# A change to a kernel

A Trainium2 kernel in raw Bass. Each change is traced through the code before it is run; then its result is given, and at the end why.

## The inputs

From the reference program:

~~~python
D_MODEL = 2048
BATCH = 1
SEQ = 256
DEPTH = 1
DEC_BATCH = 8
DEC_SEQ = 4
PAST_LEN = 2048
PAGE_SIZE = 128
RET_HEADS = 4
RET_DK = 256
RET_DV = 512
RET_CHUNK = 128
ROPE_BASE = 10000.0
RET_QK = RET_HEADS * RET_DK
RET_V = RET_HEADS * RET_DV
RWKV_HEADS = 16
RWKV_N = 64
RWKV_W = RWKV_HEADS * RWKV_N
DECAY_LORA = 64
AAA_LORA = 64
GATE_LORA = 160
SHIFT_W = 3 * RWKV_W + DECAY_LORA + AAA_LORA + GATE_LORA
D_FF = 5632
NORM_EPS = 1e-6
GN_EPS_RET = 1e-6
GN_EPS_RWKV = 64e-5
PROJ_W = 2 * RET_QK + 2 * RET_V + SHIFT_W + 2 * D_MODEL
Z_SPLITS = (RET_QK, 2 * RET_QK, 2 * RET_QK + RET_V, 2 * RET_QK + 2 * RET_V,
            2 * RET_QK + 2 * RET_V + SHIFT_W, 2 * RET_QK + 2 * RET_V + SHIFT_W + D_MODEL)
S_SPLITS = (RWKV_W, 2 * RWKV_W, 3 * RWKV_W, 3 * RWKV_W + DECAY_LORA, 3 * RWKV_W + DECAY_LORA + AAA_LORA)
kernel_name = "retention_rwkv7_gated_macaron_step"
_drawn_inputs = setup_inputs
def setup_inputs(seed: int = 0) -> dict:
    key = jax.random.key(seed)
    ks = jax.random.split(key, 32)
    f32 = jnp.float32
    L = DEPTH
    D = D_MODEL
    def nrm(k, shape, s):
        return jax.random.normal(k, shape, f32) * s
    return {
        "x_prompt": nrm(ks[0], (BATCH, SEQ, D), 1.0),
        "x_sample": nrm(ks[1], (DEC_BATCH, DEC_SEQ, D), 1.0),
        "state_ret": nrm(ks[2], (L, DEC_BATCH, RET_HEADS, RET_DK, RET_DV), 0.3),
        "state_rwkv": nrm(ks[3], (L, DEC_BATCH, RWKV_HEADS, RWKV_N, RWKV_N), 0.3),
        "state_shift": nrm(ks[4], (L, DEC_BATCH, SHIFT_W), 1.0),
        "norm_ffn1": 1.0 + nrm(ks[5], (L, D), 0.05),
        "ffn1_w_gu": nrm(ks[6], (L, D, 2 * D_FF), D ** -0.5),
        "ffn1_w_down": nrm(ks[7], (L, D_FF, D), D_FF ** -0.5),
        "norm_mix": 1.0 + nrm(ks[8], (L, D), 0.05),
        "w_in": nrm(ks[9], (L, D, PROJ_W), D ** -0.5),
        "w_ret_o": nrm(ks[10], (L, RET_V, D), RET_V ** -0.5),
        "rwkv_mu": jax.random.uniform(ks[11], (L, SHIFT_W), f32),
        "rwkv_w0": jax.random.uniform(ks[12], (L, RWKV_W), f32, -4.0, 0.0),
        "rwkv_w_up": nrm(ks[13], (L, DECAY_LORA, RWKV_W), 0.5 * DECAY_LORA ** -0.5),
        "rwkv_a0": nrm(ks[14], (L, RWKV_W), 0.5),
        "rwkv_a_up": nrm(ks[15], (L, AAA_LORA, RWKV_W), AAA_LORA ** -0.5),
        "rwkv_g_up": nrm(ks[16], (L, GATE_LORA, RWKV_W), GATE_LORA ** -0.5),
        "rwkv_k_k": 0.85 + nrm(ks[17], (L, RWKV_W), 0.05),
        "rwkv_k_a": 1.0 + nrm(ks[18], (L, RWKV_W), 0.05),
        "rwkv_r_k": nrm(ks[19], (L, RWKV_HEADS, RWKV_N), 0.1),
        "rwkv_ln_w": 1.0 + nrm(ks[20], (L, RWKV_W), 0.05),
        "rwkv_ln_b": nrm(ks[21], (L, RWKV_W), 0.01),
        "w_rwkv_o": nrm(ks[22], (L, RWKV_W, D), RWKV_W ** -0.5),
        "w_out": nrm(ks[23], (L, D, D), D ** -0.5),
        "norm_ffn2": 1.0 + nrm(ks[24], (L, D), 0.05),
        "ffn2_w_gu": nrm(ks[25], (L, D, 2 * D_FF), D ** -0.5),
        "ffn2_w_down": nrm(ks[26], (L, D_FF, D), D_FF ** -0.5),
        "norm_final": 1.0 + nrm(ks[27], (D,), 0.05),
    }
def setup_inputs(seed=0):
    import zlib
    import numpy as np
    out = dict(_drawn_inputs(seed))
    spreads = {}
    factors = {'rwkv_ln_w': 4.606, 'rwkv_ln_b': 25.687, 'norm_ffn2': 3.068}
    for name, (base, spread) in spreads.items():
        noise = np.random.default_rng([zlib.crc32(name.encode()), seed]).standard_normal(out[name].shape)
        drawn = base * np.exp(spread * noise) if base else spread * noise
        out[name] = __import__('jax').numpy.asarray(drawn.astype(out[name].dtype))
    for name, factor in factors.items():
        out[name] = (out[name] * factor).astype(out[name].dtype)
    return out
~~~

## The kernel

This version passes the check below. Parts that the changes do not touch are left out, as marked.

~~~python
from contextlib import ExitStack
import numpy as np
import concourse.bass as bass
from concourse import mybir
F32, F32R = mybir.dt.float32, mybir.dt.float32r
ALU, ACT = mybir.AluOpType, mybir.ActivationFunctionType
P = 128
D = 2048
KT = D // P
FF = 5632
HALF = FF // 2
HT = HALF // P
SEQ, SB, ST = 256, 8, 4
NS = SB * ST
T = SEQ + NS
RH, DK, DV = 4, 256, 512
# ... lines 17 to 19 left out
N = 64
# ... lines 21 to 33 left out
LEVELS = (2, 4, 8, 16, 32)
SLOTS = 4
LOADS, MIX_LOADS = 5, 8
# ... lines 37 to 39 left out
RET_PE = ("v_turned", "k_turned", "scores", "kv0", "kv1", "o_prompt") + tuple(
    f"kv_s{b}{e}" for b in range(SB) for e in "eo") + ("o_sample_turned", "norm")
RET_ACT = ("v_out", "k_out", "state0", "state1", "o_prompt_out", "o_sample_out", "squared", "root")
RET_DVE = ("v_parts", "q_owned", "masked", "k_parts", "k_owned", "o_sample_back", "done")
RW_PE = ("lora", "kk_sum", "turned", "bonus", "prod_b", "prod_k", "prod_s", "x1") + tuple(
    f"{w}{s}" for s in LEVELS for w in ("y", "d")) + ("nv", "gh") + (
    "upd0", "u1", "upd1", "u2", "upd2", "u3", "upd3", "u_s", "u_s_turned", "upd_s", "out", "mean", "var")
RW_ACT = ("gates", "square", "exps", "root", "turned_out", "eye") + tuple(f"y_out{s}" for s in LEVELS) + (
    "nv_out", "h_out", "us_out", "y_prompt_out", "y_square", "y_root")
RW_DVE = ("summed", "kk_max", "abk", "rk", "bonus", "masked_b", "masked_k", "masked_s", "x1") + tuple(
# ... lines 50 to 57 stand in the diff
    ("nv", 1.5), ("gh", 1.5), ("upd0", 1.5), ("u1", 1), ("upd1", 1.5), ("u2", 1), ("upd2", 1.5), ("u3", 1),
    ("upd3", 1.5), ("u_s", 1), ("u_s_turned", 2.5), ("out", 1.5), ("mean", 2.5), ("var", 2))
GAPS = tuple(("ret_" + n, w) for n, w in RET_GAPS) + tuple((f"rw{q}_" + n, w) for q in range(2) for n, w in RW_GAPS)
# ... lines 61 to 69 left out
def build(nc, d):
    with ExitStack() as ctx:
        place = [-(-nc.sbuf_base // 32) * 32]
        def sb(name, shape, dt=F32, at=None):
            size = int(np.prod(shape[1:])) * 4
            offset = place[0] if at is None else at
            if at is None:
                place[0] += -(-size // 32) * 32
            return nc.alloc_sbuf_tensor_at("sb_" + name, list(shape), dt, offset=offset)
        def sem(name):
            return ctx.enter_context(nc.semaphore(name))
        psum = ctx.enter_context(nc.psum_tensor("psum", [P, 8, 512], F32))
# ... lines 82 to 85 left out
        h_lo = sb("h_lo", [P, KT, T], F32R)
        mean_w = sb("mean_w", [P, P])
        head_w = sb("head_w", [P, P])
# ... lines 89 to 94 stand in the diff
        g_lo = sb("g_lo", [P, HT, T], F32R)
# ... lines 96 to 101 stand in the diff
        o_ret = sb("o_ret", [P, RH * VT, T])
        o_rw = sb("o_rw", [P, PAIRS, T])
        mix = place[0]
# ... lines 105 to 113 left out
        own = sb("own", [3 * NS, SB])
# ... lines 115 to 123 left out
        o_s = sb("o_s", [NS, DV], at=v_tok_at)
        r_scale = sb("r_scale", [P, T], at=v_tok_at + 4 * DV)
# ... lines 126 to 131 left out
        scores = sb("scores", [P, 384 + NS])
# ... lines 133 to 157 left out
        tok_s = sb("tok_s", [NS, 4, P])
# ... lines 159 to 163 left out
        ub = sb("ub", [NS, SB, P], at=own_at)
        vb = sb("vb", [NS, SB, P], at=own_at + 4 * SB * P)
# ... lines 166 to 170 left out
        nv = sb("nv", [P, 3, P], at=ym_at)
        stt = sb("stt", [P, P], at=ym_at + 12 * P)
# ... lines 173 to 177 left out
        gm = sb("gm", [P, 3, P])
# ... lines 179 to 181 left out
        um_s = sb("um_s", [NS, P])
# ... lines 183 to 186 left out
        gate_z = sb("gate_z", [P, 2, 2, T], at=zs_at)
        place[0] = mix
        or_hi = sb("or_hi", [P, RH * VT, T], F32R)
        or_lo = sb("or_lo", [P, RH * VT, T], F32R)
# ... lines 191 to 195 left out
        m_hi = sb("m_hi", [P, KT, T], F32R, at=mg_at)
        m_lo = sb("m_lo", [P, KT, T], F32R, at=mg_at + 4 * KT * T)
        gate_m = sb("gate_m", [P, 2, 2, T], at=mix + 12 * KT * T)
        prod_m = sb("prod_m", [P, 2, T], at=mix + 12 * KT * T + 16 * T)
        assert max(ffn_end, ret_end, rw_end, mix + 12 * KT * T + 24 * T) <= nc.sbuf_usable_end
        raw_landed = [sem("raw_landed0"), sem("raw_landed1")]
        hi_made, lo_made = sem("hi_made"), sem("lo_made")
        used = sem("used")
# ... lines 204 to 212 stand in the diff
        merged, merged_hi, merged_lo = sem("merged"), sem("merged_hi"), sem("merged_lo")
        o_hi, o_lo = sem("o_hi"), sem("o_lo")
        lora_shifted, lora_made = sem("lora_shifted"), sem("lora_made")
        last_made, last_sent = sem("last_made"), sem("last_sent")
        ret_pe, ret_act, ret_dve = sem("ret_pe"), sem("ret_act"), sem("ret_dve")
        rw_pe, rw_act, rw_dve, rw_pool = sem("rw_pe"), sem("rw_act"), sem("rw_dve"), sem("rw_pool")
        rc_landed = sem("rc_landed")
        pp_landed = [sem("pp_landed0"), sem("pp_landed1")]
        zs_used = sem("zs_used")
        gate_z_made = sem("gate_z_made")
        gate_z_sent = [sem("gate_z_sent0"), sem("gate_z_sent1")]
        gate_back = [sem("gate_back0"), sem("gate_back1")]
        s_landed = [sem(f"s_landed{i}") for i in range(SLOTS)]
        s_sent = [sem(f"s_sent{i}") for i in range(SLOTS)]
        s_new = sem("s_new")
        rp_sent = sem("rp_sent")
        wp_sent = [sem("wp_sent0"), sem("wp_sent1")]
        ws_sent = [sem("ws_sent0"), sem("ws_sent1")]
        stored = sem("stored")
        parted = sem("parted")
        def at(steps, name, unit):
            return unit * len(steps) + (steps.index(name) + 1)
        def is_first(i):
            return isinstance(i, int) and i == 0
        def wait(eng, s, value):
            if not (isinstance(value, int) and value <= 0):
                eng.wait_ge(s, value)
# ... lines 240 to 247 left out
            def do(self, ins, wait=True):
                ins.then_inc(self.s, 1)
                self.n += 1
                if wait:
                    self.eng.wait_ge(self.s, self.base + self.n)
# ... lines 253 to 285 left out
        def units_free_of_rwkv(eng, i):
            eng.wait_ge(rw_dve, i * (2 * len(RW_DVE)) + 2 * len(RW_DVE))
            for s in wp_sent:
                eng.wait_ge(s, i * 32 + 32)
        def mixing_over(eng):
            units_free_of_rwkv(eng, RH - 1)
            for s in ws_sent:
                eng.wait_ge(s, RH * 16)
            for s in gate_z_sent:
                eng.wait_ge(s, 8 * GATE_PAIRS)
            eng.wait_ge(last_sent, 16 * (RH + 1))
# ... lines 297 to 303 left out
        def mixed_in(eng, i):
            for s in range(2):
                eng.wait_ge(psum_free[s], i * 5 + (mix_ph[1] // 2 + 5))
# ... lines 307 to 355 left out
        def _(pe):
# ... lines 357 to 360 left out
            def pair(i, ph, j, g, nblk, nk, hi, lo, widths=(P, P), ready=None):
# ... lines 362 to 365 left out
                for jj in range(j, j + nblk):
# ... lines 367 to 369 left out
                    for _ in range(per):
# ... lines 371 to 376 left out
                                      hi[:, k, :], lo[:, k, :], k == 0, k == nk - 1)
                        col += w
# ... lines 379 to 388 stand in the diff
            def feed(n):
                norm(2 * n)
                for f in range(2):
# ... lines 392 to 396 left out
                    done = (2 * n + f) * (HT // 2)
                    def down(i):
                        pair(i, down_ph, 0, 0, 4, HT, g_hi, g_lo,
                             ready=(lambda k: (hidden_lo, done + k // 2 + 1)) if is_first(i) else None)
# ... lines 401 to 403 left out
            norm(1)
# ... lines 405 to 427 left out
            def retention(h, weave):
                def step(mm):
                    mm.then_inc(ret_pe, 1)
# ... lines 431 to 437 stand in the diff
                for m in range(VT):
                    for n in range(3):
# ... lines 440 to 446 left out
                after(ret_act, RET_ACT, "v_out")
                after(ret_dve, RET_DVE, "v_parts")
# ... lines 449 to 463 left out
                after(ret_act, RET_ACT, "k_out")
# ... lines 465 to 470 left out
                after(ret_dve, RET_DVE, "masked")
                for m in range(VT):
                    out = psum[:, 4 + m // 2, (m % 2) * SEQ:(m % 2 + 1) * SEQ]
                    pe.matmul(out, v_tok[:, 0, m * P:(m + 1) * P], scores[:, 0:SEQ], start=(m % 2 == 0), stop=False,
                              skip_group_check=True)
                    mm = pe.matmul(out[:, P:SEQ], v_tok[:, 1, m * P:(m + 1) * P], scores[:, SEQ:384], start=False,
# ... lines 477 to 479 left out
                after(ret_dve, RET_DVE, "q_owned")
                after(ret_act, RET_ACT, "state0")
                pe.sem_inc(parted, 1)
                pe.matmul(psum[0:NS, 6, :], scores[0:NS, 384:384 + NS], v_tok_s[:, :], start=True, stop=False)
                after(ret_act, RET_ACT, "state1")
                after(ret_act, RET_ACT, "o_prompt_out")
                after(ret_dve, RET_DVE, "k_owned")
                for bb in range(SB):
                    slot = bb % SLOTS
                    pe.wait_ge(s_landed[slot], h * (16 * SB // SLOTS) + 16 * (bb // SLOTS + 1))
                    for e in range(2):
                        mm = pe.matmul(psum[0:NS, 6, :], q_own[:, e, bb, :], s_ret[:, slot, e, :],
                                       start=False, stop=(bb == SB - 1 and e == 1))
                    for e in range(2):
                        u = 2 * bb + e
                        if u >= 3:
# ... lines 496 to 501 stand in the diff
                for m in range(VT):
                    mm = transpose(psum[:, 6, m * NS:(m + 1) * NS], o_s[:, m * P:(m + 1) * P], NS)
                step(mm)
                weave("ret_o_sample_turned")
                after(ret_act, RET_ACT, "squared")
                for m in range(VT):
                    mm = pe.matmul(psum[:, 7, 0:T], mean_w[:, :], o_sq[:, m, :], start=(m == 0), stop=(m == VT - 1))
                step(mm)
                weave("ret_norm")
            def rwkv(p, q, weave):
                pp, rkv, s0 = pp2[:, q], rkv2[:, q], s0_2[:, q]
                gap = f"rw{q}_"
                def step(mm):
# ... lines 515 to 521 stand in the diff
                pe.matmul(psum[:, 6, 0:T], pp[:, P:2 * P], lora[:, 1, :], start=True, stop=False)
                step(pe.matmul(psum[:, 6, 0:T], pp[0:GATE1, 2 * P:3 * P], lora[0:GATE1, 2, :], start=False, stop=True))
                weave(gap + "lora")
                after(rw_act, RW_ACT, "square")
# ... lines 526 to 528 left out
                after(rw_dve, RW_DVE, "abk")
# ... lines 530 to 536 left out
                after(rw_dve, RW_DVE, "rk")
                step(pe.matmul(psum[:, 7, 0:T], head_w[:, :], rk[:, :], start=True, stop=True))
                weave(gap + "turned")
                after(rw_act, RW_ACT, "turned_out")
                for n, s in enumerate((bc, kc)):
                    if n:
                        after(rw_dve, RW_DVE, "bonus")
                    for hd in range(2):
                        r = slice(64 * hd, 64 * hd + 64)
                        for tt in range(2):
                            cols = slice(tt * P, (tt + 1) * P)
# ... lines 548 to 551 left out
                after(rw_dve, RW_DVE, "masked_b")
                pe.sem_inc(parted, 1)
                for hd in range(2):
                    r = slice(64 * hd, 64 * hd + 64)
# ... lines 556 to 561 left out
                after(rw_dve, RW_DVE, "masked_s")
                after(rw_act, RW_ACT, "eye")
# ... lines 564 to 622 left out
                for c in range(4):
                    tt, off = divmod(c * CH, P)
                    r = slice(off, off + CH)
                    if c == 0:
                        after(rw_dve, RW_DVE, "g_out")
                        after(rw_act, RW_ACT, "h_out")
                    else:
                        after(rw_dve, RW_DVE, f"s{c}")
                        step(pe.matmul(psum[r, 4, 0:P], hT[:, tt, r], st[:, c - 1, :], start=True, stop=True))
                        weave(gap + f"u{c}")
                        after(rw_dve, RW_DVE, f"u{c}")
# ... lines 634 to 636 left out
                for bb in range(SB):
                    for hd in range(2):
                        v = slice(64 * hd, 64 * hd + 64)
                        mm = pe.matmul(psum[v, 5, bb * 8:bb * 8 + 8], s0[v, bb, :], hr[v, :, bb * ST:(bb + 1) * ST],
# ... lines 641 to 643 left out
                after(rw_act, RW_ACT, "us_out")
                step(transpose(psum[0:NS, 6, 0:P], us[:, 0, :]))
                weave(gap + "u_s_turned")
                after(rw_dve, RW_DVE, "ub")
                for t in range(2):
                    bs = slice(4 * t, 4 * t + 4)
                    pe.matmul(psum[:, 4 + t, :], tok_s[:, 1, :], ub[:, bs, :], start=True, stop=False)
                    mm = pe.matmul(psum[:, 4 + t, :], tok_s[:, 2, :], vb[:, bs, :], start=False, stop=True)
                step(mm)
                after(rw_dve, RW_DVE, "s4")
                for tt in range(2):
                    for hd in range(2):
                        v = slice(64 * hd, 64 * hd + 64)
# ... lines 657 to 663 left out
                for hd in range(2):
                    v = slice(64 * hd, 64 * hd + 64)
                    pe.matmul(psum[v, 7, SEQ:T], tok_s[:, 3, v], ms[:, 2 * hd + 1, 1, :], start=False, stop=False,
                              skip_group_check=True)
                    mm = pe.matmul(psum[v, 7, SEQ:T], um_s[:, v], ms[:, 2 * hd, 1, :], start=False, stop=True,
# ... lines 669 to 671 left out
                after(rw_dve, RW_DVE, "y")
                step(pe.matmul(psum[:, 6, 0:T], head_w[:, :], ysb, start=True, stop=True))
                weave(gap + "mean")
                after(rw_act, RW_ACT, "y_square")
                step(pe.matmul(psum[:, 4, 0:T], head_w[:, :], ksq[:, :], start=True, stop=True))
                weave(gap + "var")
            pe.wait_ge(lora_made, 1)
            pe.wait_ge(mix_loaded, 16 * MIX_LOADS)
# ... lines 680 to 686 stand in the diff
                units_of(i, Weave(MIX_BLOCKS, lambda n, q: quarter(i, (*next_ph, MIX_BLOCKS, MIX_PAIRS), n, q)))
            units_of(RH - 1, Weave(GATE_BLOCKS, lambda n, q: quarter(0, (*gates_ph, GATE_BLOCKS, GATE_PAIRS), n, q)))
            pe.wait_ge(o_lo, RH * VT)
# ... lines 690 to 692 left out
            pe.wait_ge(o_lo, RH * VT + PAIRS)
# ... lines 694 to 701 left out
            norm(3)
        @block.scalar
        def _(act):
            ch = Chain(act, act_chain)
            def split(n, first, cols=BLK):
                slot = first % 2
                act.wait_ge(raw_landed[slot], n * 8 + 16 * (first // 2 + 1))
# ... lines 709 to 726 stand in the diff
                    (b, g), (bd, _) = ffn[n][f]
                    done = (2 * n + f) * (HT // 2)
                    gates = done
                    def hidden_part(i):
                        act.wait_ge(hidden, i + (done + 1))
                        act.activation(g_hi[:, bass.ds(i * 2, 2), :], prod[:, :, :], ACT.Copy).then_inc(hidden_hi, 1)
                    def up(i):
# ... lines 734 to 740 left out
                        wait(act, hidden, i + done)
# ... lines 742 to 744 left out
                        act.sem_inc(psum_free[g % 2], 1)
# ... lines 746 to 752 left out
            norm(1)
# ... lines 754 to 800 left out
            def gates_quarter(n, q):
                b, g = gates_ph
                if q == 0 and n + 1 < GATE_BLOCKS:
                    split(0, b + n + 1)
                if q == 3 and n % 2 == 1:
                    j = n // 2
                    act.wait_ge(used, b + n + 1)
                    wait(act, gate_z_sent[j % 2], 16 * (j // 2))
                    s = 2 * ((g + j) % 2)
                    act.activation(gate_z[:, j % 2, :, :], psum[:, s:s + 2, 0:T], ACT.Sigmoid).then_inc(gate_z_made, 1)
                    act.wait_ge(gate_z_made, j + 1)
                    act.sem_inc(psum_free[(g + j) % 2], 1)
            def retention(h, weave):
                def step(ins):
                    ins.then_inc(ret_act, 1)
                def after(s, steps, name):
                    act.wait_ge(s, at(steps, name, h))
                mixed_in(act, h)
                wait(act, rw_dve, h * (2 * len(RW_DVE)))
                for s in wp_sent:
                    wait(act, s, h * 32)
                after(ret_pe, RET_PE, "v_turned")
# ... lines 823 to 826 left out
                after(ret_pe, RET_PE, "k_turned")
# ... lines 828 to 837 left out
                    after(ret_pe, RET_PE, f"kv{e}")
                    step(act.activation(s_out[:, e, :], psum[:, 6 + e, :], ACT.Copy))
                weave("ret_kv1")
# ... lines 841 to 846 stand in the diff
                after(ret_dve, RET_DVE, "o_sample_back")
                after(ret_act, RET_ACT, "o_prompt_out")
                step(act.activation(o_sq[:, :, :], o_T[:, :, :], ACT.Square))
                weave("ret_o_sample_turned")
                after(ret_pe, RET_PE, "norm")
                step(act.activation(r_scale[:, :], psum[:, 7, 0:T], ACT.Sqrt, bias=eps_c[:, 0:1], scale=float(D // DV)))
                weave("ret_norm")
            def rwkv(i, q, weave):
# ... lines 855 to 857 left out
                def step(ins):
                    ins.then_inc(rw_act, 1)
                def after(s, steps, name):
                    act.wait_ge(s, at(steps, name, p))
# ... lines 862 to 866 left out
                act.wait_ge(zs_used, i + 1)
                step(act.activation(ksq[:, :], rkv[:, 1, :], ACT.Square, scale=c(C_KK)))
                weave(gap + "lora")
                after(rw_dve, RW_DVE, "summed")
# ... lines 871 to 874 left out
                after(rw_dve, RW_DVE, "kk_max")
                step(act.activation(kn[:, :], kn[:, :], ACT.Sqrt))
# ... lines 877 to 880 left out
                step(act.activation(tok_s[:, :, :].rearrange("p b c -> p (b c)"), psum[0:NS, 6, :], ACT.Copy))
                ch.do(act.activation(xm[:, :, :], ident[:, :].unsqueeze(1).broadcast_to([P, 4, P]), ACT.Copy), wait=False)
                step(act.activation(xm_s[:, :, :], ident[0:NS, 0:NS].unsqueeze(1).broadcast_to([NS, 2, NS]), ACT.Copy))
# ... lines 884 to 916 left out
                act.wait_ge(rw_dve, at(RW_DVE, "done", p))
            def units_of(i, weave):
                retention(i, weave)
                act.wait_ge(ret_dve, at(RET_DVE, "done", i))
# ... lines 921 to 927 left out
            def with_projections(i):
                def mine(n, q):
                    if (n, q) == (last_block(0), 3):
                        act.wait_ge(zs_used, i + 1)
# ... lines 932 to 936 left out
            for k in range(RH * VT):
# ... lines 938 to 942 left out
            act.wait_ge(o_lo, RH * VT)
# ... lines 944 to 961 left out
            norm(3)
        @block.vector
        def _(dve):
# ... lines 965 to 971 left out
            def norm(r):
                dve.wait_ge(root_made, r + 1)
                do(dve.reciprocal(scale[:, :], scale[:, :]))
                def tile(k):
                    out = x[:, k, :] if r == 3 else prod[:, k % 2, :]
                    dve.scalar_tensor_tensor(out=out, in0=x[:, k, :], scalar=gains[:, r, k:k + 1], in1=scale[:, :],
                                             op0=ALU.mult, op1=ALU.mult).then_inc(normed, 1)
# ... lines 979 to 986 left out
                        dve.tensor_tensor(h_lo[:, k, :], prod[:, k % 2, :], h_hi[:, k, :].bitcast(F32),
                                          ALU.subtract).then_inc(normed_lo, 1)
# ... lines 989 to 995 stand in the diff
                    (b, g), (bd, gd) = ffn[n][f]
                    done = (2 * n + f) * (HT // 2)
                    gates = done
                    def product(i):
                        dve.wait_ge(used, i * 4 + (b + 4))
                        dve.wait_ge(gate_made, i + (gates + 1))
                        wait(dve, hidden_lo, i + done)
                        s = 2 * ((g + 1) % 2)
                        dve.tensor_tensor(prod[:, :, :], psum[:, s:s + 2, 0:T], gate[:, :, :], ALU.mult).then_inc(hidden, 1)
                        dve.wait_ge(hidden, i + (done + 1))
                        dve.sem_inc(psum_free[(g + 1) % 2], 1)
                    def low(i):
                        dve.wait_ge(hidden_hi, i + (done + 1))
                        pr = bass.ds(i * 2, 2)
                        dve.tensor_tensor(g_lo[:, pr, :], prod[:, :, :], g_hi[:, pr, :].bitcast(F32),
# ... lines 1011 to 1023 left out
                    add(4, 8, bd, gd, DOWN, 0.5, f == 1)
            def add(times, per, b, g, cols, factor, final):
                def take(i, j):
                    dve.wait_ge(used, i * per + (b + (j + 1) * per // 2))
                    s = 2 * ((g + j) % 2)
                    pr = bass.ds(i * 4 + 2 * j, 2)
                    do(dve.scalar_tensor_tensor(out=x[:, pr, :], in0=psum[:, s:s + 2, 0:T], scalar=factor, in1=x[:, pr, :],
# ... lines 1031 to 1044 stand in the diff
            split(0, b)
            split(0, b + 1)
            split(0, b + 2, LORA2)
# ... lines 1048 to 1053 left out
            def shift(out, tmp, z, mu):
# ... lines 1055 to 1058 left out
                do(dve.scalar_tensor_tensor(out=out[:, 0:SEQ], in0=tmp[:, 0:SEQ], scalar=mu, in1=z[:, 1:1 + SEQ],
                                            op0=ALU.mult, op1=ALU.add), wait=False)
                do(dve.scalar_tensor_tensor(out=oq, in0=tq, scalar=mu, in1=zq[:, :, 1:], op0=ALU.mult, op1=ALU.add))
# ... lines 1062 to 1070 left out
            dve.sem_inc(lora_shifted, 1)
            dve.sem_inc(last_made, 1)
            def rotate(i, ph, j):
# ... lines 1074 to 1077 left out
                def times(n, bank, t):
                    do(dve.scalar_tensor_tensor(out=rot[:, n, :], in0=psum[:, bank, 0:T], scalar=factor,
                                                in1=trig[:, t, :], op0=ALU.mult, op1=ALU.mult), wait=(n == 1))
# ... lines 1081 to 1085 left out
                dve.sem_inc(psum_free[(g + j) % 2], 1)
                do(dve.tensor_tensor(qk[:, 2 * (j - 3) + 1, :], rot[:, 0, :], rot[:, 1, :], ALU.add))
# ... lines 1088 to 1092 left out
            def shifts(i):
                mixed_in(dve, i)
                for q in range(2):
                    dve.wait_ge(pp_landed[q], i * 32 + 32)
                    for a in range(3):
                        z = zs[:, a, q, :]
                        do(dve.tensor_copy(samples(z[:, 1 + SEQ:])[:, :, 0], pp2[:, q, C_SHIFT + a * SB:C_SHIFT + (a + 1) * SB]))
                        shift(rkv2[:, q, a, :], rot[:, a % 2, :], z, pp2[:, q, C_MU + a:C_MU + a + 1])
                dve.wait_ge(last_sent, i * 16 + 16)
                for a in range(3):
                    for q in range(2):
                        z = zs[:, a, q, :]
                        do(dve.tensor_copy(last[:, 2 * a + q, 0:1], z[:, SEQ:SEQ + 1]), wait=False)
                        do(dve.tensor_copy(last[:, 2 * a + q, 1:], samples(z[:, 1 + SEQ:])[:, :, ST]), wait=(a + q == 3))
                dve.sem_inc(zs_used, 1)
                dve.sem_inc(last_made, 1)
            def retention(h, weave):
                def after(s, steps, name):
                    dve.wait_ge(s, at(steps, name, h))
                def step(ins):
# ... lines 1113 to 1118 stand in the diff
                decay = rc[:, C_QD:C_KD].rearrange("p (b t) -> p b t", t=NS)
                for e in range(2):
                    ins = dve.tensor_tensor(q_own[:, e, :, :], qk[:, e, SEQ:T].unsqueeze(1).broadcast_to([P, SB, NS]),
                                            decay, ALU.mult)
# ... lines 1123 to 1125 left out
                after(ret_pe, RET_PE, "scores")
                do(dve.tensor_tensor(scores[:, 0:SEQ], psum[:, 4, 0:SEQ], rc[:, 0:SEQ], ALU.mult), wait=False)
                do(dve.tensor_tensor(scores[:, SEQ:384], psum[:, 5, 0:P], rc[:, 0:P], ALU.mult), wait=False)
                step(dve.tensor_tensor(scores[0:NS, 384:384 + NS], psum[0:NS, 5, P:P + NS], rc[0:NS, 384:384 + NS], ALU.mult))
                weave("ret_scores")
                after(ret_act, RET_ACT, "k_out")
                rest = slice(2 * NS, 3 * NS)
                step(dve.tensor_tensor(k_3[rest, :], k_s[rest, :], k_3[rest, :].bitcast(F32), ALU.subtract))
                after(ret_dve, RET_DVE, "k_parts")
# ... lines 1135 to 1140 stand in the diff
                        after(ret_pe, RET_PE, f"kv_s{bb}{e}")
                        bank = (7, 4, 5)[(2 * bb + n) % 3]
# ... lines 1143 to 1148 stand in the diff
                weave("ret_o_sample_turned")
                after(ret_act, RET_ACT, "root")
                do(dve.reciprocal(r_scale[:, :], r_scale[:, :]), wait=False)
                do(dve.tensor_tensor(o_T[:, :, :], o_T[:, :, :], vg[:, 1, :, :], ALU.mult))
                step(dve.tensor_tensor(o_ret[:, bass.ds(h * VT, VT), :], o_T[:, :, :],
                                       r_scale[:, :].unsqueeze(1).broadcast_to([P, VT, T]), ALU.mult))
                after(ret_dve, RET_DVE, "done")
                weave("ret_norm")
            def rwkv(i, q, weave):
# ... lines 1158 to 1160 left out
                def after(s, steps, name):
                    dve.wait_ge(s, at(steps, name, p))
                def step(ins):
                    ins.then_inc(rw_dve, 1)
                def c(n):
                    return pp[:, n:n + 1]
                def mul(out, a, b, wait=True):
                    do(dve.tensor_tensor(out, a, b, ALU.mult), wait=wait)
                r_, k_, v_ = (rkv[:, n, :] for n in range(3))
                do(dve.tensor_scalar(c(C_OKA), c(C_KA), -1.0, 1.0, ALU.mult, ALU.add), wait=False)
                after(rw_act, RW_ACT, "gates")
                do(dve.tensor_tensor_scan(csum[:, 0, :], run_m[:, :], wag[:, 0, :], 0.0, ALU.mult, ALU.add))
# ... lines 1173 to 1175 left out
                after(rw_dve, RW_DVE, "summed")
                step(dve.tensor_scalar(kn[:, :], psum[:, 7, 0:T], float(N), 1e-24, ALU.mult, ALU.max))
                do(dve.tensor_scalar(k2[:, :], wag[:, 1, :], c(C_KA), c(C_OKA), ALU.mult, ALU.add))
                mul(k2[:, :], k_, k2[:, :], wait=False)
                weave(gap + "kk_sum")
                after(rw_act, RW_ACT, "root")
                do(dve.reciprocal(kn[:, :], kn[:, :]))
                weave(gap + "kk_root")
                do(dve.scalar_tensor_tensor(out=kk[:, :], in0=k_, scalar=c(C_KK), in1=kn[:, :], op0=ALU.mult, op1=ALU.mult))
                after(rw_act, RW_ACT, "exps")
                mul(bc[:, :], kk[:, :], wag[:, 1, :])
                do(dve.scalar_tensor_tensor(out=ar[:, 0, :], in0=kk[:, :], scalar=-1.0, in1=decays[:, 2, :],
                                            op0=ALU.mult, op1=ALU.mult), wait=False)
                mul(ar[:, 1, :], r_, decays[:, 0, :], wait=False)
                mul(kc[:, :], k2[:, :], decays[:, 1, :], wait=False)
                step(dve.tensor_tensor(bc[:, :], bc[:, :], decays[:, 1, :], ALU.mult))
                after(rw_dve, RW_DVE, "abk")
                step(dve.scalar_tensor_tensor(out=rk[:, :], in0=k2[:, :], scalar=c(C_RK), in1=r_, op0=ALU.mult, op1=ALU.mult))
                weave(gap + "kk_exps")
                after(rw_pe, RW_PE, "bonus")
                step(dve.scalar_tensor_tensor(out=bonus[:, :], in0=psum[:, 7, 0:T], scalar=float(N), in1=v_,
                                              op0=ALU.mult, op1=ALU.mult))
# ... lines 1198 to 1212 left out
                for hd in range(2):
                    ins = dve.tensor_tensor(ms[:, 2 * hd:2 * hd + 2, :, :].rearrange("p a b i -> p a (b i)"),
                                            psum[0:NS, 4 + hd, 0:4 * NS].rearrange("p (a b) -> p a b", a=2), tri2, ALU.mult)
# ... lines 1216 to 1218 left out
                do(dve.tensor_tensor(xt[:, :, :], lm[:, :, :], ident[:, :].unsqueeze(1).broadcast_to([P, 4, P]), ALU.add), wait=False)
                do(dve.tensor_tensor(xt_s[:, :, :], lm_s[:, :, :], ident[0:NS, 0:NS].unsqueeze(1).broadcast_to([NS, 2, NS]),
                                     ALU.add), wait=False)
                after(rw_pe, RW_PE, "x1")
                ev = xm_s[:, :, :].rearrange("p q (b two) -> p q b two", two=2)[:, :, :, 0]
                do(dve.tensor_tensor(ev, ev, psum[0:NS, 5, 256:288].rearrange("p (q b) -> p q b", q=2), ALU.add), wait=False)
                ev = xm[:, :, :].rearrange("p q (b two) -> p q b two", two=2)[:, :, :, 0]
                step(dve.tensor_tensor(ev, ev, psum[:, 5, 0:256].rearrange("p (q b) -> p q b", q=4), ALU.add))
                weave(gap + "x1")
                for s in LEVELS:
                    weave(gap + f"y{s}")
                    after(rw_pe, RW_PE, f"d{s}")
                    if s == 2:
                        x2 = xt_s[:, :, :].rearrange("p q (b two s) -> p q b two s", two=2, s=s)
                        for hd in range(2):
                            do(dve.tensor_tensor(x2[:, hd, :, 1], x2[:, hd, :, 1],
                                                 psum[0:NS, 7, 256 + 16 * hd:272 + 16 * hd].rearrange("p (b s) -> p b s", s=s),
                                                 ALU.add), wait=False)
                    if s < 32:
                        x2 = xm[:, :, :].rearrange("p q (b two s) -> p q b two s", two=2, s=s)[:, :, :, 0]
                        do(dve.tensor_tensor(x2, x2, psum[:, 6, 0:256].rearrange("p (q b s) -> p q b s", q=4, s=s), ALU.add),
                           wait=False)
                    x2 = xt[:, :, :].rearrange("p q (b two s) -> p q b two s", two=2, s=s)[:, :, :, 1]
                    step(dve.tensor_tensor(x2, x2, psum[:, 7, 0:256].rearrange("p (q b s) -> p q b s", q=4, s=s), ALU.add))
                    after(rw_dve, RW_DVE, f"x{s}")
# ... lines 1244 to 1246 left out
                do(dve.tensor_copy(gm[0:NS, 2, :], psum[0:NS, 5, 256:384]), wait=False)
                do(dve.tensor_copy(um[0:CH, 0, :], psum[0:CH, 5, 0:P]), wait=False)
                step(dve.tensor_copy(gm[:, 0:2, :].rearrange("p a b -> p (a b)"), psum[:, 5, 0:256]))
# ... lines 1250 to 1252 left out
                for n in range(1, 5):
# ... lines 1254 to 1256 left out
                    else:
                        do(dve.tensor_tensor(stt[:, :], psum[:, 7, 0:P], st[:, n - 2, :], ALU.add))
                    step(dve.scalar_tensor_tensor(out=st[:, n - 1, :], in0=stt[:, :], scalar=decays[:, 0, n * CH - 1:n * CH],
                                                  in1=blocks_m[:, :], op0=ALU.mult, op1=ALU.mult))
                    after(rw_dve, RW_DVE, f"s{n}")
                    weave(gap + f"upd{n - 1}")
                    if n < 4:
                        tt, off = divmod(n * CH, P)
                        rr = slice(off, off + CH)
                        after(rw_pe, RW_PE, f"u{n}")
# ... lines 1267 to 1276 stand in the diff
                for hd in range(2):
                    v = slice(64 * hd, 64 * hd + 64)
                    do(dve.tensor_tensor(s0[v, :, :], s0[v, :, :],
                                         psum[v, 4:6, :].rearrange("p q (b c) -> p (q b) c", b=4)[:, :, v], ALU.add),
                       wait=(hd == 1))
                end = decays[:, 0, SEQ:T].rearrange("p (b t) -> p b t", t=ST)[:, :, ST - 1]
                step(dve.tensor_tensor(s0[:, :, :], s0[:, :, :], end.unsqueeze(2).broadcast_to([P, SB, N]), ALU.mult))
                after(rw_act, RW_ACT, "y_prompt_out")
                step(dve.tensor_tensor(ysb[:, SEQ:T], psum[:, 7, SEQ:T], us[:, 1, :], ALU.add))
                weave(gap + "out")
                after(rw_pe, RW_PE, "mean")
                step(dve.tensor_tensor(yc[:, :], ysb[:, :], psum[:, 6, 0:T], ALU.subtract))
# ... lines 1289 to 1302 stand in the diff
                    rwkv(i, q, weave)
            split(0, mix_ph[0])
            for n in range(MIX_BLOCKS):
# ... lines 1306 to 1310 left out
            ch.loop(RH - 1, lambda i: units_of(i, Weave(MIX_BLOCKS, lambda n, q: quarter(i, next_ph, n, q))))
            units_of(RH - 1, Weave(GATE_BLOCKS, gates_quarter))
            mixing_over(dve)
            for k in range(RH * VT):
                dve.wait_ge(o_hi, k + 1)
                dve.tensor_tensor(or_lo[:, k, :], o_ret[:, k, :], or_hi[:, k, :].bitcast(F32), ALU.subtract).then_inc(o_lo, 1)
            def product(i, j, n):
# ... lines 1318 to 1321 left out
                pr = bass.ds(i * 4 + 2 * j, 2)
                if n == 0:
                    ins = dve.tensor_tensor(part[:, pr, :], psum[:, s:s + 2, 0:T], gate_m[:, j, :, :], ALU.mult)
                else:
                    wait(dve, merged_lo, i * 2 + j)
                    ins = dve.tensor_tensor(prod_m[:, :, :], psum[:, s:s + 2, 0:T], gate_m[:, j, :, :], ALU.mult)
                ins.then_inc(gate_used, 1)
                dve.wait_ge(gate_used, i * 2 + (n * PAIRS + j + 1))
                dve.sem_inc(psum_free[(g + j) % 2], 1)
                if n:
                    dve.tensor_tensor(prod_m[:, :, :], prod_m[:, :, :], part[:, pr, :], ALU.add).then_inc(merged, 1)
                    dve.wait_ge(merged_hi, i * 2 + (j + 1))
                    dve.tensor_tensor(m_lo[:, pr, :], prod_m[:, :, :], m_hi[:, pr, :].bitcast(F32),
# ... lines 1335 to 1344 left out
            for k in range(PAIRS):
                dve.wait_ge(o_hi, RH * VT + k + 1)
# ... lines 1347 to 1359 left out
        def _(pool):
            for dst, src in ((x, "x"), (mean_w, "mean_w"), (head_w, "head_w"), (ident, "ident"), (gains, "gains")):
                pool.dma_start(dst[:], d[src]).then_inc(loaded, 16)
# ... lines 1363 to 1372 left out
            def move(dst, src, done):
                pool.sem_inc(parted, 1)
                pool.dma_start(dst, src).then_inc(done, 16)
# ... lines 1376 to 1378 left out
            def mix_step(i, final=False):
                if not is_first(i):
                    pool.wait_ge(rw_dve, i * (2 * len(RW_DVE)))
# ... lines 1382 to 1385 left out
                def bring(bb):
                    s = bb % SLOTS
                    wait(pool, s_sent[s], i * per + 16 * (bb // SLOTS))
# ... lines 1389 to 1393 left out
                for e in range(2):
                    pool.wait_ge(ret_act, at(RET_ACT, f"state{e}", i))
                    move(d["ret_p"][i, e], s_out[:, e, :], rp_sent)
                for bb in range(SB):
                    pool.wait_ge(s_new, i * (2 * SB) + 2 * bb + 2)
# ... lines 1399 to 1401 left out
                pool.wait_ge(ret_dve, at(RET_DVE, "done", i))
                units_free_of_retention(pool, i)
                for q in range(2):
                    p = i * 2 + q
                    for n, s in enumerate((1,) + LEVELS):
                        if s == 1:
                            pool.wait_ge(rw_dve, at(RW_DVE, "masked_s", p))
                        elif s == 2:
                            pool.wait_ge(rw_dve, at(RW_DVE, "x1", p))
                        else:
                            pool.wait_ge(rw_pe, at(RW_PE, f"y{s // 2}", p))
# ... lines 1413 to 1415 left out
                        pool.tensor_tensor(lm[:, :, :], mt[:, :, :], levels_m[:, n, :].unsqueeze(1).broadcast_to([P, 4, P]),
                                           ALU.mult).then_inc(rw_pool, 1)
                    pool.wait_ge(rw_dve, at(RW_DVE, "s4", p))
# ... lines 1419 to 1421 left out
                    pool.wait_ge(rw_dve, at(RW_DVE, "s_s", p))
                    move(d["rwkv_s"][p], s0_2[:, q, :, :], ws_sent[q])
                    if not final:
                        pool.wait_ge(rw_dve, at(RW_DVE, "done", p))
# ... lines 1426 to 1434 left out
def consts():
# ... lines 1436 to 1463 left out
    return {k: np.ascontiguousarray(v, dtype=f) for k, v in dict(
        mean_w=np.full((P, P), 1.0 / D), head_w=(j // N == i // N) / N, ident=np.eye(P),
        tri=tri, levels_m=lev, tri_s=np.stack([mine & (js < is_), mine & (js <= is_)], 1),
        own=np.arange(3 * NS)[:, None] % NS // ST == np.arange(SB)[None, :], blocks_m=(j // N == i // N),
        run_m=np.tile(run, (P, 1)), trig=np.stack([np.cos(ang), np.sin(ang)], 1), rc=rc).items()}
def kernel(**inputs):
# ... lines 1470 to 1550 left out
    d["gates"] = nc.dram_tensor("gates", (2, PAIRS // 2, 2, P, 2, T), F32).ap()
# ... lines 1552 to 1565 left out
~~~

## The check

Each version is built for the chip and then run in the instruction-level simulator with its race detector on. The run must end, and the outputs must be finite and agree with the reference within bounds. A version can fail by a data race, a semaphore race, a deadlock, NaN or inf, wrong values, a read of memory that it has not written, or a refusal by the build. The simulator fills memory that was never written with NaN and refuses most reads of bytes that still belong to an earlier tile. The race detector takes semaphore waits and drains, with what follows from them, as order. Queue order serves between TensorE's matmuls and transposes, except in the row-tile case below; on another engine it does not order a compute instruction's write after an earlier compute instruction's read, whatever the distance. It also counts as data races, when nothing orders them, two engines on one PSUM bank and 32-partition quadrant, reads included; two matmuls from different row tiles of one tiling mode into one bank and quadrant; and two Pool instructions in which different Q7 cores both read or both write the same 16 partitions, the cores being counted from each operand's start partition. A wait on an engine's compute instruction covers its earlier compute instructions. Most reads of SBUF or PSUM bytes last written under another tensor's name are refused, padding included.

## Change 1, to the kernel above

~~~diff
--- before.py
+++ after.py
@@ -50,8 +50,8 @@
     f"x{s}" for s in LEVELS) + (
     "g_out", "s1", "u1", "s2", "u2", "s3", "u3", "s4", "ub", "s_s", "y", "centred", "done")
 RW_POOL = ("lm1",) + tuple(f"lm{s}" for s in LEVELS)
-RET_GAPS = (("v_turned", 2), ("k_turned", 1.5), ("scores", 2), ("kv1", 1.5), ("o_prompt", 1.5), ("o_sample", 1.5),
-            ("o_sample_turned", 2), ("norm", 1))
+RET_GAPS = (("v_turned", 2), ("k_turned", 1.5), ("scores", 2), ("kv1", 1.5), ("o_prompt", 1.5), ("kv_s3", 2.5), ("kv_s5", 2),
+            ("o_sample", 1.5), ("o_sample_turned", 2), ("norm", 3))
 RW_GAPS = (("lora", 3), ("kk_sum", 3), ("kk_root", 3), ("kk_exps", 3), ("turned", 2), ("prod_k", 2), ("prod_s", 3),
            ("x1", 2)) + tuple(
     (f"{w}{s}", 1.5) for s in LEVELS for w in ("y", "d")) + (
@@ -89,6 +89,7 @@
         ident = sb("ident", [P, P])
         gains = sb("gains", [P, 4, KT])
         eps_c = sb("eps_c", [P, 2])
+        first_root = sb("first_root", [P, 1])
         arena = place[0]
         x = sb("x", [P, KT, T])
         g_hi = sb("g_hi", [P, HT, T], F32R)
@@ -96,6 +97,7 @@
         gate = sb("gate", [P, 2, T])
         prod = sb("prod", [P, 2, T])
         sq = sb("sq", [P, 2, T])
+        sum_sq = sb("sum_sq", [P, 2, T])
         scale = sb("scale", [P, T])
         ffn_end = place[0]
         place[0] = arena
@@ -204,9 +206,9 @@
         psum_free = [sem("psum_free0"), sem("psum_free1")]
         loaded, mix_loaded = sem("loaded"), sem("mix_loaded")
         spilled, x_back = sem("spilled"), sem("x_back")
+        eps_made = sem("eps_made")
         act_chain, dve_chain = sem("act_chain"), sem("dve_chain")
-        x_made = sem("x_made")
-        squares, square_used, root_made = sem("squares"), sem("square_used"), sem("root_made")
+        squares, mean_made, root_made = sem("squares"), sem("mean_made"), sem("root_made")
         normed, normed_hi, normed_lo = sem("normed"), sem("normed_hi"), sem("normed_lo")
         gate_made, gate_used = sem("gate_made"), sem("gate_used")
         hidden, hidden_hi, hidden_lo = sem("hidden"), sem("hidden_hi"), sem("hidden_lo")
@@ -379,10 +381,10 @@
                         u += 1
                     mm.then_inc(used, 1)
             def norm(r):
-                for k in range(KT):
-                    pe.wait_ge(squares, r * KT + k + 1)
-                    pe.matmul(psum[:, 4, 0:T], mean_w[:, :], sq[:, k % 2, :],
-                              start=(k == 0), stop=(k == KT - 1)).then_inc(square_used, 1)
+                pe.wait_ge(squares, r + 1)
+                for k in range(2):
+                    mm = pe.matmul(psum[:, 4, 0:T], mean_w[:, :], sum_sq[:, k, :], start=(k == 0), stop=(k == 1))
+                mm.then_inc(mean_made, 1)
             pe.wait_ge(loaded, 16 * LOADS)
             def normed_by(r):
                 return lambda k: (normed_lo, r * KT + k + 1)
@@ -431,7 +433,7 @@
                 def after(s, steps, name):
                     pe.wait_ge(s, at(steps, name, h))
                 mixed_in(pe, h)
-                pe.wait_ge(rw_dve, h * (2 * len(RW_DVE)))
+                wait(pe, rw_act, h * (2 * len(RW_ACT)))
                 for tt in range(2):
                     for m in range(VT):
                         mm = transpose(psum[:, 4 + tt, m * P:(m + 1) * P], vg[:, 0, m, tt * P:(tt + 1) * P])
@@ -496,6 +498,8 @@
                             pe.wait_ge(s_new, h * (2 * SB) + (u - 2))
                         step(pe.matmul(psum[:, (7, 4, 5)[u % 3], :], k_own[:, bb, e * P:(e + 1) * P], v_3[:, :],
                                        start=True, stop=True))
+                    if bb in (3, 5):
+                        weave(f"ret_kv_s{bb}")
                 weave("ret_o_sample")
                 after(ret_act, RET_ACT, "o_sample_out")
                 pe.sem_inc(parted, 1)
@@ -515,7 +519,7 @@
                     mm.then_inc(rw_pe, 1)
                 def after(s, steps, name):
                     pe.wait_ge(s, at(steps, name, p))
-                pe.wait_ge(rw_dve, p * len(RW_DVE))
+                wait(pe, rw_act, p * len(RW_ACT))
                 pe.wait_ge(pp_landed[q], (p - q) * 16 + 32)
                 pe.matmul(psum[:, 4, 0:T], pp[0:64, 0:P], lora[0:64, 0, :], start=True, stop=True)
                 pe.matmul(psum[:, 5, 0:T], pp[64:P, 0:P], lora[64:P, 0, :], start=True, stop=True)
@@ -680,7 +684,7 @@
             projections(0)
             def units_of(i, weave):
                 retention(i, weave)
-                pe.wait_ge(ret_dve, at(RET_DVE, "done", i))
+                pe.wait_ge(ret_act, at(RET_ACT, "root", i))
                 for q in range(2):
                     rwkv(i * 2 + q, q, weave)
             with pe.Fori(0, RH - 1) as i:
@@ -709,18 +713,14 @@
                 wait(act, used, n + (first - 1))
                 act.activation(w_hi[:, slot, 0:cols], raw[:, slot, 0:cols], ACT.Copy).then_inc(hi_made, 1)
             def norm(r):
-                for k in range(KT):
-                    if k % 2 == 0:
-                        act.wait_ge(x_made, r * (KT // 2) + k // 2 + 1)
-                    wait(act, square_used, r * KT + k - 1)
-                    act.activation(sq[:, k % 2, :], x[:, k, :], ACT.Square).then_inc(squares, 1)
-                act.wait_ge(square_used, (r + 1) * KT)
+                act.activation(first_root[:, :], eps_c[:, 0:1], ACT.Sqrt)
+                act.wait_ge(mean_made, r + 1)
                 act.activation(scale[:, :], psum[:, 4, 0:T], ACT.Sqrt, bias=eps_c[:, 0:1]).then_inc(root_made, 1)
                 if r < 3:
                     for k in range(KT):
                         act.wait_ge(normed, r * KT + k + 1)
                         act.activation(h_hi[:, k, :], prod[:, k % 2, :], ACT.Copy).then_inc(normed_hi, 1)
-            act.wait_ge(loaded, 16 * LOADS)
+            act.wait_ge(eps_made, 1)
             def feed(n):
                 norm(2 * n)
                 for f in range(2):
@@ -841,6 +841,8 @@
                 after(ret_pe, RET_PE, "o_prompt")
                 step(act.activation(o_T[:, :, 0:SEQ], psum[:, 4:6, :].rearrange("p b (m t) -> p (b m) t", m=2), ACT.Copy))
                 weave("ret_o_prompt")
+                weave("ret_kv_s3")
+                weave("ret_kv_s5")
                 after(ret_pe, RET_PE, f"kv_s{SB - 1}o")
                 step(act.activation(o_s[:, :], psum[0:NS, 6, :], ACT.Copy))
                 weave("ret_o_sample")
@@ -989,7 +991,14 @@
             dve.wait_ge(loaded, 16 * LOADS)
             do(dve.memset(eps_c[:, 0:1], EPS), wait=False)
             do(dve.memset(eps_c[:, 1:2], GN_EPS))
-            dve.sem_inc(x_made, KT // 2)
+            dve.sem_inc(eps_made, 1)
+            def sum_squares(pr):
+                do(dve.tensor_tensor(sq[:, :, :], x[:, pr, :], x[:, pr, :], ALU.mult))
+                do(dve.tensor_tensor(sum_sq[:, :, :], sum_sq[:, :, :], sq[:, :, :], ALU.add))
+            do(dve.tensor_tensor(sum_sq[:, :, :], x[:, 0:2, :], x[:, 0:2, :], ALU.mult))
+            for k in range(2, KT, 2):
+                sum_squares(slice(k, k + 2))
+            dve.sem_inc(squares, 1)
             def feed(n):
                 norm(2 * n)
                 for f in range(2):
@@ -1031,14 +1040,18 @@
                                                 op0=ALU.mult, op1=ALU.add))
                     dve.sem_inc(psum_free[(g + j) % 2], 1)
                     if final:
-                        dve.sem_inc(x_made, 1)
+                        sum_squares(pr)
                 def body(i, tail=True):
                     for j in range(per):
                         split(i * per, b + j, cols)
                         if j == per // 2:
                             take(i, 0)
                     take(i, 1)
+                if final:
+                    do(dve.memset(sum_sq[:, :, :], 0.0))
                 ch.loop(times, body)
+                if final:
+                    dve.sem_inc(squares, 1)
             feed(0)
             norm(1)
             b, g = lora_ph
@@ -1113,6 +1126,7 @@
                     ins.then_inc(ret_dve, 1)
                 for s in wp_sent:
                     wait(dve, s, h * 32)
+                mixed_in(dve, h)
                 after(ret_act, RET_ACT, "v_out")
                 step(dve.tensor_tensor(v_3[NS:2 * NS, :], psum[NS:2 * NS, 6, :], v_3[NS:2 * NS, :].bitcast(F32), ALU.subtract))
                 dve.wait_ge(rc_landed, h * 16 + 16)
@@ -1135,6 +1149,7 @@
                 step(dve.tensor_tensor(k_own[:, :, :], k_3[:, :].bitcast(F32).unsqueeze(1).broadcast_to([3 * NS, SB, DK]),
                                        own[:, :].unsqueeze(2).broadcast_to([3 * NS, SB, DK]), ALU.mult))
                 weave("ret_kv1")
+                shifts(h)
                 weave("ret_o_prompt")
                 for bb in range(SB):
                     for n, e in enumerate("eo"):
@@ -1143,6 +1158,8 @@
                         dve.scalar_tensor_tensor(out=s_ret[:, bb % SLOTS, n, :], in0=s_ret[:, bb % SLOTS, n, :],
                                                  scalar=rc[:, C_KD + 3:C_KD + 4], in1=psum[:, bank, :], op0=ALU.mult,
                                                  op1=ALU.add).then_inc(s_new, 1)
+                    if bb in (3, 5):
+                        weave(f"ret_kv_s{bb}")
                 weave("ret_o_sample")
                 after(ret_pe, RET_PE, "o_sample_turned")
                 step(dve.tensor_copy(o_T[:, :, SEQ:T], psum[:, 6, 0:VT * NS].rearrange("p (m t) -> p m t", m=VT)))
@@ -1267,10 +1284,10 @@
                         step(dve.tensor_tensor(um[rr, tt, :], psum[rr, 4, 0:P], gm[rr, tt, :], ALU.add))
                         weave(gap + f"u{n}")
                 weave(gap + "u_s")
+                own_b = own[0:NS, :].unsqueeze(2).broadcast_to([NS, SB, P])
+                mul(vb[:, :, :], tok_s[:, 3, :].unsqueeze(1).broadcast_to([NS, SB, P]), own_b, wait=False)
                 after(rw_pe, RW_PE, "u_s_turned")
-                do(dve.tensor_tensor(um_s[:, :], psum[0:NS, 6, 0:P], gm[0:NS, 2, :], ALU.add), wait=False)
-                own_b = own[0:NS, :].unsqueeze(2).broadcast_to([NS, SB, P])
-                mul(vb[:, :, :], tok_s[:, 3, :].unsqueeze(1).broadcast_to([NS, SB, P]), own_b)
+                do(dve.tensor_tensor(um_s[:, :], psum[0:NS, 6, 0:P], gm[0:NS, 2, :], ALU.add))
                 step(dve.tensor_tensor(ub[:, :, :], um_s[:, :].unsqueeze(1).broadcast_to([NS, SB, P]), own_b, ALU.mult))
                 weave(gap + "u_s_turned")
                 after(rw_pe, RW_PE, "upd_s")
@@ -1289,14 +1306,13 @@
                 weave(gap + "mean")
                 after(rw_act, RW_ACT, "y_root")
                 do(dve.reciprocal(kn[:, :], kn[:, :]))
+                weave(gap + "var")
                 mul(yc[:, :], yc[:, :], kn[:, :])
                 do(dve.tensor_scalar(yc[:, :], yc[:, :], c(C_LNW), c(C_LNB), ALU.mult, ALU.add))
                 do(dve.tensor_tensor(yc[:, :], yc[:, :], bonus[:, :], ALU.add))
                 step(dve.tensor_tensor(o_rw[:, bass.ds(p, 1), :].rearrange("p a t -> p (a t)"), yc[:, :], wag[:, 2, :], ALU.mult))
                 after(rw_dve, RW_DVE, "done")
-                weave(gap + "var")
             def units_of(i, weave):
-                shifts(i)
                 retention(i, weave)
                 units_free_of_retention(dve, i)
                 for q in range(2):
~~~

### Trace

1. Hunks in order.
   - RET_GAPS gains kv_s3 and kv_s5, and norm goes from 1 to 3.
   - `first_root` is added below the arena, and `sum_sq` between `sq` and `scale`.
   - Semaphores `x_made` and `square_used` are replaced by `eps_made` and `mean_made`.
   - PE `norm` becomes two matmuls over `sum_sq` in bank 4.
   - PE retention and rwkv start on `rw_act` instead of `rw_dve`.
   - PE gets two new weaves in the kv loop.
   - PE `units_of` waits `ret_act` root instead of `ret_dve` done.
   - ACT `norm` gets a first Sqrt and one wait, and the ACT start wait is now `eps_made`.
   - ACT gets two weaves.
   - DVE makes the squares and sums.
   - DVE `retention` gets `mixed_in`, and `shifts(h)` moves in after `weave("ret_kv1")`.
   - `vb` is written before the u_s_turned wait.
   - DVE `weave(gap + "var")` moves up, and `shifts(i)` leaves `units_of`.

2. Norm counts. `squares` is incremented once at the start and once per final `add`. Those finals are after feed 0, after mixing and after feed 1, which the four uses of `norm(r)` and the old `x_made` arithmetic require. PE waits r+1 = 1, 2, 3, 4. `mean_made` rises once per norm and ACT waits r+1. In `add(4, 8, ...)`, `pr` runs 0..1, 2..3, and up to 14..15, so all 16 tiles are summed, after the memset. The memset and every DVE compute op of `take` and `sum_squares` there go through `do` with a wait. The counts close.

3. `sum_sq` bytes from the arena: x 18432, g_hi 25344, g_lo 25344, gate, prod and sq 2304 each, so sq is 73728..76032, `sum_sq` 76032..78336 and `scale` ends at 79488. Could m_hi/m_lo (36864 contiguous bytes) lie there during the w_out add? `mg_at` is left out. The old ACT code wrote `sq` after the first `x_made` of that same add, while PE still read m_lo. So the pair avoids 73728..76032. Starting at 76032 it would run to 112896, past the `gate_m` and `prod_m` range that starts at 82944, so it ends before `sq`. PE's previous reads of `sum_sq` precede `mean_made`, `root_made` and DVE's norm. This closes.

4. `first_root` is written four times by ACT. Between two of them ACT waits `normed`, which DVE raises after `root_made` from a later ACT instruction, so the earlier write is covered. `eps_c` is read after `eps_made`, incremented behind a waited `do`. Both operands are SBUF F32, legal for ACT.

5. PE start on `rw_act`. The last ACT step is y_root, reading bank 4. PE's var matmul waited y_square. DVE's last PSUM read is `yc` minus bank 6, and PE's var matmul takes `ksq` squared from that `yc`; the y_square lines are left out, but that data use needs centred first. The `s_s` read of banks 4:6 precedes `y`. PE does not write SBUF. For the root wait, squared waits o_sample_back, which follows the DVE reads of banks 7, 4, 5 and 6. This closes on the printed lines.

6. `weave(gap + "var")` on DVE now precedes the final `yc` operations. Does another engine hold the quarter back until done? ACT's `act.wait_ge(rw_dve, at(RW_DVE, "done", p))` is the last line of its rwkv, after its weaves. `kn` and `yc` already stay live across the kk_root and mean weaves. No cycle appears. `vb` reads `tok_s`, made at turned_out well before; what else shares `own_at` is left out.

7. `shifts(h)`: what needs `zs_used` early? For the projection weave ACT has `if (n, q) == (last_block(0), 3): act.wait_ge(zs_used, i + 1)`. Two blocks per pair put this at quarter 7 (from 0). RET weights before shifts are 2+1.5+2+1.5 = 7. The RW weights sum to 57.5 per q, so the total is 19.5+115 = 134.5. With 10 pairs, hence 20 blocks and 80 quarters, 7 units give about 4.2 quarters, so ACT reaches the wait after the point where DVE runs shifts. No deadlock for units 0 to 2. Pool's `last` send is left out.

8. Unit RH-1 uses `gates_quarter`. `gate_z = sb("gate_z", [P, 2, 2, T], at=zs_at)` lies on `zs`. Its half j=0 is 2304 bytes, over the a=0 rows that shifts reads as `z = zs[:, a, q, :]`. What orders ACT's first Sigmoid after those reads? At n=1, q=3 ACT waits `act.wait_ge(used, b + n + 1)`; the `gate_z_sent` wait has value 0 and is skipped. There is no `zs_used` in the body.

9. Timing of that quarter. The gates are 2·2048 columns, so 32 tiles, 32 blocks and 128 quarters. After kv1: 7·128/134.5 = 6.66. After o_prompt: 8.5·128/134.5 = 8.09. Quarter 7 therefore falls in ACT's `weave("ret_o_prompt")`, as the split by weight suggests (`Weave` itself is left out). Even a later placement leaves only order through the other engines.

10. Order through other engines. Before the change, `shifts(i)` preceded DVE's v_parts; PE waited v_parts and ACT waited PE, so the reads came first. Now DVE issues v_parts, q_owned, masked, k_parts and k_owned, all before `shifts(h)`. ACT's o_prompt step waits PE's o_prompt, which needs only masked. PE's block 1 needs DVE's split of block 1, made in an earlier weave. So nothing in ACT's path to the Sigmoid depends on a DVE instruction after shifts. The first such link is `s_new` from the kv_s loop, met after ret_o_prompt.

11. Could the calling lines on ACT (left out) hold a `zs_used` wait? One before `units_of(RH - 1, ...)` would now block v_out, which DVE needs before shifts, and so hang. Only a guard inside a wrapper would save it, and none is printed. The Trainium skill's overview says engines run in parallel and unsynchronized concurrent access to the same memory is a real hazard.

12. Ranking: norm, PSUM and weave moves close. The remaining fault is ACT writing `gate_z` over `zs` in the last unit while DVE's moved shifts still read it, with no wait between. The race detector would be expected to report it as a data race; wrong values could follow but would be met later.

Verdict before the run: it fails with a data race (chance of passing: 16 in 100).

### Result

The version failed with a data race.

~~~text
RaceCondition: Single-core race (core 0)
WRITE(sb_gate_z_135) without proper synchronization with prior op READ(sb_zs_70) which is DVE instruction #1086, but this WRITE is only synchronized with DVE instructions through #1078.
Prior Instruction I-14608 : DVE TensorScalarPtr out=[dt.float32@sb_rkv_100_set+256:[[1728, 128], [1, 32]]] in=[dt.float32@sb_rot_83_set+256:[[576, 128], [1, 32]], dt.float32@sb_pp_98_set+408:[[838, 128], [1, 1]], dt.float32@sb_zs_70_set+258:[[1782, 128], [5, 8], [1, 4]]] op0=AluOpType.mult reverse0=False op1=AluOpType.add reverse1=False apply_transpose=False is_tensor_scalar_addr=False is_scalar_tensor_tensor=True is_tensor_tensor_scan=False negate_second_output=False  update:S[dve_chain]++1
Current Instruction I-11832 : ACT Activation wait:S[used]>=229 out=[dt.float32@sb_gate_z_135_set:[[1152, 128], [1, 576]]] in=[dt.float32@psum_set:[[4096, 128], [512, 2], [1, 288]], 0, 1, 0] func=ActivationFunctionType.Sigmoid  update:S[gate_z_made]++1
~~~

## Trying a fix

Steps 8 to 10 found this fault. ACT's Sigmoid, I-11832, writes the first 576 elements of `gate_z` behind `used` >= 229, while DVE's `shifts`, I-14608, reads `zs` from element 258. The write is ordered only through DVE #1078, eight short of #1086. It needs `zs_used` at RH.

~~~diff
--- before.py
+++ after.py
@@ -806,4 +806,5 @@
                     j = n // 2
                     act.wait_ge(used, b + n + 1)
+                    act.wait_ge(zs_used, RH)
                     wait(act, gate_z_sent[j % 2], 16 * (j // 2))
                     s = 2 * ((g + j) % 2)
~~~

`shifts` raises `zs_used` once per unit behind a waited copy, so RH covers every read of `zs` before either half of `gate_z` is written. The risk is a cycle: ACT would wait in `weave("ret_o_prompt")`, but DVE reaches `shifts(h)` needing only `k_out` and earlier quarters, and units 0 to 2 hold the like wait. Left-out lines of `Weave` and Pool's sends, or a second race behind this one, remain the doubt. Chance of passing: 86 in 100.

The patched version passed the check.

The run confirms that the wait on `zs_used` cures the race and closes no cycle; the patched version was not run on a chip. Every line of the change stays. The first Sigmoid can no longer run beside `shifts`; at later pairs the wait is already met. The forecast's "needing only `k_out` and earlier quarters" is false: `shifts` also waits `mixed_in`, `pp_landed` and `last_sent`.

## Why change 1 failed

The deciding rule is the check's: between engines only waits and drains, with what follows from them, give order. In the passing kernel the early `shifts(i)` protected the first Sigmoid: PE waited v_parts, which DVE issued after it, and ACT waited PE. The Trainium skill's overview calls unsynchronized access to one memory a real hazard, so wrong values could appear on a chip too.

The trace in hindsight. The forecast was right. Steps 8 and 10 decided it.

False step: 10, "which needs only masked". Before its o_prompt matmuls PE also waits v_out, v_parts and k_out. None of them comes after the moved shifts, so the finding stands.

Also false: step 7's 20 blocks. The two halves of the first feed take 2·(44 + 32) = 152 blocks and the lora 3. The message's `used` count at n=1 makes b equal to 227, which leaves 227 − 155 = 72 blocks for the four units, or 18 blocks and 72 quarters each. Seven units of weight then give about 3.7 quarters, still before quarter 7, so the conclusion stands.

Step 3 rests on `mg_at`, step 5 partly on y_square lines, step 6 on `own_at`, step 7 on `last_block` and step 9 on `Weave`, all left out. The patched version keeps those changes and passes, which settles the doubts of steps 3, 5, 6 and 7 in the simulator. It does not show where quarter 7 falls. Step 11's doubt over a hidden guard is settled by the message.

To carry over. When a block of reads is moved later on one engine, check which other engine overwrites aliased bytes, and whether its waits still follow from the moved reads or from an instruction after them.
